# Output bias of the last column block's second row tile moved into the accumulation on the tensor engine, with the closing statistics and gain reading PSUM directly

A Trainium2 kernel in raw Bass, reviewed for correctness before it was run.

## The reference

~~~python
import jax, jax.numpy as jnp
from jax import lax
import numpy as np
D_MODEL = 2048
BATCH = 1
SEQ = 256
DEPTH = 2
N_MIXERS = 2
N_HEADS = 16
HEAD_DIM = D_MODEL // N_HEADS
ATTN_WIDTH = N_HEADS * HEAD_DIM
MOBA_BLOCK = 256
MOBA_TOPK = 3
Q_CHUNK = 8
ROPE_THETA = 10000.0
CONV_WIDTH = D_MODEL
CONV_K = 31
RMS_EPS = 1e-6
LN_EPS = 1e-5
NEG = -1e30
N_ATTN_LAYERS = (DEPTH + 1) // 2
N_CONV_LAYERS = DEPTH // 2
kernel_name = "hybrid_moba_conformer_sandwich"
def rms_norm(x, g):
    xf = x.astype(jnp.float32)
    y = xf * lax.rsqrt(jnp.mean(xf * xf, axis=-1, keepdims=True) + RMS_EPS)
    return (y * g.astype(jnp.float32)).astype(x.dtype)
def layer_norm(x, g, b):
    xf = x.astype(jnp.float32)
    mu = jnp.mean(xf, axis=-1, keepdims=True)
    var = jnp.mean(jnp.square(xf - mu), axis=-1, keepdims=True)
    y = (xf - mu) * lax.rsqrt(var + LN_EPS)
    return (y * g.astype(jnp.float32) + b.astype(jnp.float32)).astype(x.dtype)
def apply_rope(t):
    s, d = t.shape[2], t.shape[3]
    half = d // 2
    inv_freq = 1.0 / (ROPE_THETA ** (jnp.arange(half, dtype=jnp.float32) * 2.0 / d))
    ang = jnp.arange(s, dtype=jnp.float32)[:, None] * inv_freq[None, :]
    cos, sin = jnp.cos(ang), jnp.sin(ang)
    tf = t.astype(jnp.float32)
    t1, t2 = tf[..., :half], tf[..., half:]
    return jnp.concatenate([t1 * cos - t2 * sin, t2 * cos + t1 * sin], axis=-1).astype(t.dtype)
def moba_attention(q, k, v):
    b, h, s, d = q.shape
    nb = -(-s // MOBA_BLOCK)
    pad = nb * MOBA_BLOCK - s
    kp = jnp.pad(k, ((0, 0), (0, 0), (0, pad), (0, 0)))
    vp = jnp.pad(v, ((0, 0), (0, 0), (0, pad), (0, 0)))
    k_blk = kp.reshape(b, h, nb, MOBA_BLOCK, d)
    v_blk = vp.reshape(b, h, nb, MOBA_BLOCK, d)
    k_mean = jnp.mean(k_blk.astype(jnp.float32), axis=3)
    scale = d ** -0.5
    q_blk = jnp.arange(s) // MOBA_BLOCK
    gate = jnp.einsum('bhsd,bhnd->bhsn', q.astype(jnp.float32), k_mean)
    past = jnp.arange(nb)[None, :] < q_blk[:, None]
    gate = jnp.where(past, gate, NEG)
    kk = min(MOBA_TOPK, nb)
    _, sel = lax.top_k(gate, kk)
    sel_valid = sel < q_blk[:, None]
    b_idx = jnp.arange(b)[:, None, None, None]
    h_idx = jnp.arange(h)[None, :, None, None]
    n_chunks = s // Q_CHUNK
    def chunk(c):
        start = c * Q_CHUNK
        qc = lax.dynamic_slice_in_dim(q, start, Q_CHUNK, axis=2)
        selc = lax.dynamic_slice_in_dim(sel, start, Q_CHUNK, axis=2)
        validc = lax.dynamic_slice_in_dim(sel_valid, start, Q_CHUNK, axis=2)
        j = start // MOBA_BLOCK
        k_own = lax.dynamic_index_in_dim(k_blk, j, axis=2, keepdims=False)
        v_own = lax.dynamic_index_in_dim(v_blk, j, axis=2, keepdims=False)
        k_sel = k_blk[b_idx, h_idx, selc]
        v_sel = v_blk[b_idx, h_idx, selc]
        s_own = jnp.einsum('bhqd,bhkd->bhqk', qc, k_own).astype(jnp.float32) * scale
        s_sel = jnp.einsum('bhqd,bhqnkd->bhqnk', qc, k_sel).astype(jnp.float32) * scale
        qpos = start + jnp.arange(Q_CHUNK)
        kpos = j * MOBA_BLOCK + jnp.arange(MOBA_BLOCK)
        s_own = jnp.where(kpos[None, :] <= qpos[:, None], s_own, NEG)
        s_sel = jnp.where(validc[..., None], s_sel, NEG)
        scores = jnp.concatenate(
            [s_own, s_sel.reshape(b, h, Q_CHUNK, kk * MOBA_BLOCK)], axis=-1)
        p = jax.nn.softmax(scores, axis=-1).astype(v.dtype)
        p_own = p[..., :MOBA_BLOCK]
        p_sel = p[..., MOBA_BLOCK:].reshape(b, h, Q_CHUNK, kk, MOBA_BLOCK)
        return (jnp.einsum('bhqk,bhkd->bhqd', p_own, v_own)
                + jnp.einsum('bhqnk,bhqnkd->bhqd', p_sel, v_sel))
    outs = lax.map(chunk, jnp.arange(n_chunks))
    return outs.transpose(1, 2, 0, 3, 4).reshape(b, h, s, d)
def moba_mixer(hn, w_in, w_out):
    b, s, _ = hn.shape
    proj = hn @ w_in
    q, k, v, z = jnp.split(proj, 4, axis=-1)
    to_heads = lambda t: t.reshape(b, s, N_HEADS, HEAD_DIM).transpose(0, 2, 1, 3)
    q, k, v = apply_rope(to_heads(q)), apply_rope(to_heads(k)), to_heads(v)
    o = moba_attention(q, k, v).transpose(0, 2, 1, 3).reshape(b, s, ATTN_WIDTH)
    return (o * jax.nn.silu(z)) @ w_out
def conformer_mixer(hn, w_in, b_in, w_dw, b_dw, ln_g, ln_b, w_out, b_out):
    proj = hn @ w_in
    ab = proj[..., :2 * CONV_WIDTH] + b_in
    z = proj[..., 2 * CONV_WIDTH:]
    a, g = jnp.split(ab, 2, axis=-1)
    u = a * jax.nn.sigmoid(g)
    u = lax.conv_general_dilated(
        u, w_dw[:, None, :].astype(u.dtype), window_strides=(1,),
        padding=((CONV_K - 1, 0),), dimension_numbers=('NWC', 'WIO', 'NWC'),
        feature_group_count=CONV_WIDTH) + b_dw
    u = jax.nn.silu(layer_norm(u, ln_g, ln_b))
    return (u * jax.nn.silu(z)) @ w_out + b_out
def setup_inputs(seed: int = 0) -> dict:
    key = jax.random.key(seed)
    ks = jax.random.split(key, 16)
    f32 = jnp.float32
    nrm = lambda k, shape, scale: jax.random.normal(k, shape, f32) * scale
    return {
        "x": nrm(ks[0], (BATCH, SEQ, D_MODEL), 1.0),
        "pre_norm_g": 1.0 + nrm(ks[1], (DEPTH, D_MODEL), 0.05),
        "post_norm_g": 1.0 + nrm(ks[2], (DEPTH, D_MODEL), 0.05),
        "attn_w_in": nrm(ks[3], (N_ATTN_LAYERS, D_MODEL, 4 * ATTN_WIDTH), D_MODEL ** -0.5),
        "attn_w_out": nrm(ks[4], (N_ATTN_LAYERS, ATTN_WIDTH, D_MODEL), ATTN_WIDTH ** -0.5),
        "conv_w_in": nrm(ks[5], (N_CONV_LAYERS, D_MODEL, 3 * CONV_WIDTH), D_MODEL ** -0.5),
        "conv_b_in": nrm(ks[6], (N_CONV_LAYERS, 2 * CONV_WIDTH), 0.02),
        "conv_w_dw": nrm(ks[7], (N_CONV_LAYERS, CONV_K, CONV_WIDTH), CONV_K ** -0.5),
        "conv_b_dw": nrm(ks[8], (N_CONV_LAYERS, CONV_WIDTH), 0.02),
        "conv_ln_g": 1.0 + nrm(ks[9], (N_CONV_LAYERS, CONV_WIDTH), 0.05),
        "conv_ln_b": nrm(ks[10], (N_CONV_LAYERS, CONV_WIDTH), 0.02),
        "conv_w_out": nrm(ks[11], (N_CONV_LAYERS, CONV_WIDTH, D_MODEL), CONV_WIDTH ** -0.5),
        "conv_b_out": nrm(ks[12], (N_CONV_LAYERS, D_MODEL), 0.02),
    }
def reference(x, pre_norm_g, post_norm_g, attn_w_in, attn_w_out, conv_w_in, conv_b_in,
              conv_w_dw, conv_b_dw, conv_ln_g, conv_ln_b, conv_w_out, conv_b_out):
    for i in range(DEPTH):
        hn = rms_norm(x, pre_norm_g[i])
        li = i // N_MIXERS
        if i % N_MIXERS == 0:
            y = moba_mixer(hn, attn_w_in[li], attn_w_out[li])
        else:
            y = conformer_mixer(hn, conv_w_in[li], conv_b_in[li], conv_w_dw[li], conv_b_dw[li],
                                conv_ln_g[li], conv_ln_b[li], conv_w_out[li], conv_b_out[li])
        x = x + rms_norm(y, post_norm_g[i])
    return x
_drawn_inputs = setup_inputs
def setup_inputs(seed=0):
    import zlib
    import numpy as np
    out = dict(_drawn_inputs(seed))
    spreads = {}
    factors = {'conv_b_in': 4.332, 'conv_ln_b': 4.847}
    for name, (base, spread) in spreads.items():
        noise = np.random.default_rng([zlib.crc32(name.encode()), seed]).standard_normal(out[name].shape)
        drawn = base * np.exp(spread * noise) if base else spread * noise
        out[name] = __import__('jax').numpy.asarray(drawn.astype(out[name].dtype))
    for name, factor in factors.items():
        out[name] = (out[name] * factor).astype(out[name].dtype)
    return out
~~~

## The kernel before

This version passed the check below.

Parts that the change does not touch are left out, as marked.

~~~python
import numpy as np
from contextlib import ExitStack
import concourse.bass as bass
from concourse import mybir
P = 128
SEQ = 256
D = 2048
MT = SEQ // P
KT = D // P
NCOL = 512
SL_K = 2
SLICES = KT // SL_K
RING = 4
LOADS = 4
G = 4
NG = D // NCOL
HALF = 64
TAPS = 31
PAD = TAPS - 1
UW = PAD + SEQ
SCALE = float(P) ** -0.5
RMS_EPS = 1e-6
LN_EPS = 1e-5
S_QKVZ = 0
S_OUT0 = S_QKVZ + 4 * NG * SLICES
S_AG = S_OUT0 + NG * SLICES
S_Z = S_AG + 2 * NG * SLICES
S_OUT1 = S_Z + NG * SLICES
V_PRE0, V_PRE1, V_BA, V_BG, V_BDW, V_LNG, V_LNB = range(0, 7 * KT, KT)
NPRE = 2 * KT
NVEC = 5 * KT
ROOT_AT = 27
STAT_AT = 25
ROWS_AT = (7, 9, 11, 23)
LEAD = 2
SPLIT_AFTER = ((), (), (2,), (3,), (4, 5), (6,), (7, 8), (9,))
FINE = 2
SQUARES_AFTER = (1, 2, 3, 5)
STAGED = 4
OUT_PARTS = ([slice(c, c + NCOL) for c in range(0, D, NCOL)],
             [slice(0, 768), slice(768, 1408), slice(1408, 1792), slice(1792, D)])
BLK = 32
BIASED_AT = {(0, 20): 1, (1, 14): 2, (2, 9): 3, (3, 5): 4, (4, 2): 5, (4, 26): 6, (5, 22): 7}
GLU_AT = {(0, 25): 1, (1, 19): 2, (2, 14): 3, (3, 10): 4, (4, 7): 5, (5, 1): 6, (5, 27): 7}
# ... lines 45 to 48 left out
FINAL_AT = (0, 4, 8, 10)
SILU_AT = (1, 6)
# ... lines 51 to 54 left out
TURN_Q, TURN_K = 15, 24
SCORES_AT = 26
TURN_P, VALUES_AT, GATE_ROWS_AT, TURN_U, SPLIT_U = 2, 4, 7, 8, 13
DW_ROWS = TAPS * KT // 4
def build(nc, x, pre_g, post_g, w_in0, w_out0, w_in1, b_in, w_dw, b_dw, ln_g, ln_b, w_out1, b_out,
          rope_cos, rope_sin, identity, causal, out):
    f32, f32r = mybir.dt.float32, mybir.dt.float32r
    ALU, ACT, AX = mybir.AluOpType, mybir.ActivationFunctionType, mybir.AxisListType
    ctx = ExitStack()
    with ctx:
        def sem(name):
            return ctx.enter_context(nc.semaphore(name))
        arena = ctx.enter_context(nc.sbuf_tensor("arena", [P, 207 * 256], f32))
        KB = 1024
# ... lines 69 to 81 left out
        A = 80 * KB
# ... lines 83 to 85 left out
        B = 112 * KB
# ... lines 87 to 90 left out
        z_row1 = at("z_row1", B + 16 * KB, [P, MT, D])
        y1 = at("y1", B, [P, MT, D])
        zT = at("zT", B, [P, KT - G, SEQ])
        gpost1 = at("gpost1", A + 16 * KB, [P, D])
        bout = at("bout", A + 24 * KB, [P, D])
        Dr = 144 * KB
        q_row = at("q_row", Dr, [P, MT, NCOL])
# ... lines 98 to 102 left out
        junk0 = at("junk0", Dr + 12 * KB, [P, NCOL])
        y0 = at("y0", Dr, [P, MT, D])
        ag_row = at("ag_row", Dr, [P, 2, MT, NCOL])
        sig = at("sig", Dr + 8 * KB, [P, 2, 2, SEQ])
        u_pad = at("u_pad", Dr + 12 * KB, [P, KT, UW])
        junk2 = at("junk2", B, [P, NCOL])
        yg1 = at("yg1", A, [P, MT, D])
        vT_hi = at("vT_hi", Dr, [P, KT, SEQ], f32r)
        vT_lo = at("vT_lo", Dr + 16 * KB, [P, KT, SEQ], f32r)
        C = 176 * KB
        v_row = at("v_row", C, [P, MT, NCOL])
        z_row = at("z_row", C + 4 * KB, [P, MT, NCOL])
        u_row = at("u_row", C + 8 * KB, [P, MT, NCOL])
        pT = at("pT", C + 12 * KB, [P, G, 3 * P])
        cT = at("cT", C, [P, KT, SEQ])
        uT = at("uT", C + 27 * KB, [P, G, SEQ])
        junk1 = at("junk1", C + 16 * KB, [P, NCOL])
        vec_rows = at("vec_rows", C, [NVEC, P])
        dw_rows = at("dw_rows", C + 512, [DW_ROWS, 4, P])
        pre_rows = at("pre_rows", C + 2 * KB + 512, [NPRE, P])
        vec = at("vec", C + 20 * KB, [P, NPRE + NVEC])
        taps = at("taps", C + 20 * KB + 512, [P, TAPS * KT])
        cos_t = at("cos_t", C + 22 * KB + 512, [P, MT, P])
        sin_t = at("sin_t", C + 23 * KB + 512, [P, MT, P])
        ident = at("ident", C + 24 * KB + 512, [P, P])
        mask = at("mask", C + 25 * KB, [P, P])
        small = at("small", C + 25 * KB + 512, [P, 128])
        idle = at("idle", C + 26 * KB + 512, [P, P], mybir.dt.bfloat16)
        ssq = small[:, 2:10].rearrange("p (m n) -> p m n", m=MT)
        mean_sq = small[:, 10:12]
        mean_sum = small[:, 0:2]
        mean_part = small[:, 110:112]
        w_first = [(at(f"w_first_hi{i}", off, [P, SL_K, NCOL], f32r), at(f"w_first_lo{i}", off + 4 * KB, [P, SL_K, NCOL], f32r))
                   for i, off in enumerate((C, C + 8 * KB, Dr + 16 * KB, Dr + 24 * KB))]
        rms = [small[:, 12 + 2 * i:14 + 2 * i] for i in range(4)]
        row_max = small[:, 20:28].rearrange("p (h m) -> p h m", h=G)
        neg_max = small[:, 28:36].rearrange("p (h m) -> p h m", h=G)
        row_sum = small[:, 36:44].rearrange("p (h m) -> p h m", h=G)
        inv_sum = small[:, 44:52].rearrange("p (h m) -> p h m", h=G)
        bn = small[:, 52:100].rearrange("p (m n s) -> p m n s", m=MT, n=NG)
        mv = small[:, 100:104].rearrange("p (m s) -> p m s", m=MT)
        rstd = small[:, 104:106]
        var_eps = small[:, 106:108]
        m_half = small[:, 108:110]
        acc = ctx.enter_context(nc.psum_tensor("acc", [P, 2, MT, NCOL], f32))
        X = [ctx.enter_context(nc.psum_tensor(f"X{i}", [P, NCOL], f32)) for i in range(4)]
        raw_ready = [sem(f"raw_ready{i}") for i in range(LOADS)]
        hi_ready = [sem(f"hi_ready{i}") for i in range(RING)]
        lo_ready = [sem(f"lo_ready{i}") for i in range(RING)]
# ... lines 152 to 168 left out
        gpost0_in = sem("gpost0_in")
        bcast1_in = sem("bcast1_in")
        vec_T = sem("vec_T")
        vec_ready = sem("vec_ready")
# ... lines 173 to 175 left out
        xlo_ready = sem("xlo_ready")
        ssq_ready = sem("ssq_ready")
        ms_ready = sem("ms_ready")
        rms_ready = sem("rms_ready")
# ... lines 180 to 199 left out
        tap_ready = sem("tap_ready")
        conv_step = sem("conv_step")
        conv_done = sem("conv_done")
        masked = sem("masked")
        cR_done = sem("cR_done")
        c_ready = sem("c_ready")
        bn_ready = sem("bn_ready")
        mv_ready = sem("mv_ready")
        var_ready = sem("var_ready")
        rstd_ready = sem("rstd_ready")
        stat_ready = sem("stat_ready")
        centred = sem("centred")
        norm_ready = sem("norm_ready")
        zT_done = sem("zT_done")
        z_turned = sem("z_turned")
        silu_ready = sem("silu_ready")
        t_ready = sem("t_ready")
        vhi_ready, vlo_ready = sem("vhi_ready"), sem("vlo_ready")
        y_ready = sem("y_ready")
        yg_ready = sem("yg_ready")
        o_ready = sem("o_ready")
        row0_done = sem("row0_done")
        part_ready = sem("part_ready")
        row1_done = sem("row1_done")
        stored = sem("stored")
        def conv_bank(e):
            return X[1 + e % 2]
        def out0_bank(n, m):
            return X[2 + m][:] if n == 2 else acc[:, n % 2, m]
        block = ctx.enter_context(nc.Block())
        def cols(w):
            return w.rearrange("(t p) n -> p t n", p=P)
        def rounds(first, it, per, s):
            in_loop = first == S_AG and not isinstance(it, int)
            shift = RING if in_loop or first + s >= S_AG + RING else 0
            return it * (per // RING) + (first + s - shift) // RING + 1
        def apart(first, it, s):
            return first == S_AG and isinstance(it, int) and it == 0 and s < RING
        def hi_of(first, it, s):
            return w_first[s][0][:] if apart(first, it, s) else w_hi[:, s % RING]
        def lo_of(first, it, s):
            return w_first[s][1][:] if apart(first, it, s) else w_lo[:, s % RING]
        def units(h, m):
            return SLICES + (RING * m + h + 1 if h < RING else RING + h + 1)
        def x_chunk(h):
            return h if h < 4 else 2 + h // 2
        def of_tile(t, even, pair, count):
            return (even, t // 2 + 1) if t % 2 == 0 else (pair, count)
        def loaded(first, it, per, s):
# ... lines 249 to 253 left out
        def _(sp):
# ... lines 255 to 266 left out
            def x_load(first, last):
                c = slice(first * SEQ, (last + 1) * SEQ)
                sp.dma_start(xrow[:, :, c], xv[:, :, c]).then_inc(x_in[x_chunk(first)], 16)
            def w_load(n, first, last, done):
                k = 2 * SL_K * n
                sp.dma_start(raw[:, n, first:last + 1], wv[:, k + first:k + last + 1, 0:NCOL]).then_inc(done, 16)
            sp.dma_start(ident[:], identity).then_inc(ident_in, 16)
            x_load(0, 0)
            w_load(0, 0, 0, tile_in[0])
# ... lines 276 to 301 left out
            for j in range(16):
                n, part = OUT0_ORDER[2 * j]
                load(S_OUT0, 0, 32, j, w_out0[0], n * NCOL, part // 2)
                if j == 3:
                    sp.wait_ge(w_used[RING - 1], rounds(S_OUT0, 0, 0, -1))
                    sp.dma_start(gpost0[:], post_g[0:1].to_broadcast([P, D])).then_inc(gpost0_in, 16)
            def pair_load(i, j):
                    u = S_AG // 2 + j
# ... lines 310 to 323 left out
            for j in range(8):
                pair_load(0, j)
                if j == 6:
                    sp.wait_ge(w_used[RING - 1], rounds(S_OUT0, 0, 0, 4 * SLICES - 1))
                    sp.dma_start(brow[:], b_in[0:1].to_broadcast([P, 2 * D])).then_inc(bias_in, 16)
            with sp.Fori(1, NG) as i:
                for j in range(8):
# ... lines 331 to 334 left out
            for j in range(16):
                n, part = OUT1_ORDER[2 * j]
                load(S_OUT1, 0, 32, j, w_out1[0], n * NCOL, part // 2)
                if j == 5:
                    sp.wait_ge(w_used[RING - 1], rounds(S_OUT1, 0, 0, -1))
                    sp.dma_start(gpost1[:], post_g[1:2].to_broadcast([P, D])).then_inc(bcast1_in, 16)
                    sp.dma_start(bout[:], b_out[0:1].to_broadcast([P, D])).then_inc(bcast1_in, 16)
            ov = out.rearrange("b (m p) n -> p (b m) n", p=P)
            n = 0
# ... lines 344 to 350 left out
        def _(pe):
            def row_products(first, s, m, hi, lo):
                par = ((first + s) // SLICES) % 2
                a, rows = acc[:, par, m], slice(m * P, (m + 1) * P)
# ... lines 355 to 360 left out
                return last
            def slice_products(first, it, per, s, hi, lo, place=None, banks=None):
                slot = s % RING
                block_no, part = place or (s // SLICES, s % SLICES)
# ... lines 365 to 388 left out
            def acc_free(b):
# ... lines 390 to 394 left out
                if o >= 32:
                    pe.wait_ge(y_ready, MT * (o - 31))
            def input_T(layer, h):
                if layer == 0:
# ... lines 399 to 467 left out
            pe.wait_ge(pre_in, 16)
            nc.tensor.transpose(X[3][:, 0:NPRE], pre_rows[:], ident[0:NPRE, 0:NPRE]).then_inc(vec_T, 1)
            keep_clock(3)
            input_T(0, 0)
# ... lines 472 to 529 left out
            for s in last_slices:
                pe.wait_ge(lo_ready[s % RING], rounds(S_OUT0, 0, 0, s))
                last = row_products(S_OUT0, s, 0, uT_hi, uT_lo)
            last.then_inc(row0_done, 1)
            for s in last_slices:
                if s == last_slices[-1]:
# ... lines 536 to 587 left out
            def conv_rows(j):
# ... lines 589 to 593 left out
                for m in range(MT):
                    for c in range(G):
                        last = nc.tensor.transpose(X[3 - 3 * m][:, c * P:(c + 1) * P],
                                                   cT[:, G * j + c, m * P:(m + 1) * P], ident[:])
                    last.then_inc(cR_done, 1)
            def statistics_wide():
                pe.wait_ge(rstd_ready, 1)
                for i, stat in enumerate((mv[:, :, 0], rstd)):
                    for m in range(MT):
                        last = nc.tensor.matmul(X[1][:, i * SEQ + m * P:i * SEQ + (m + 1) * P],
                                                stat[:, m:m + 1].to_broadcast([P, P]), ident[:],
                                                start=True, stop=True)
                last.then_inc(stat_ready, 1)
# ... lines 607 to 611 left out
            for s in range(4 * SLICES):
# ... lines 613 to 615 left out
                if s == 3:
                    conv_input_pair(2 * NG - 1, 1, False)
                if s in ROWS_AT:
                    conv_rows(ROWS_AT.index(s))
                if s == STAT_AT:
                    statistics_wide()
            for s in range(4 * SLICES):
                n, part = OUT1_ORDER[s]
                if part == 0:
                    acc_free(32 + n)
                if n == 0 and part % 2 == 0:
                    pe.wait_ge(vlo_ready, part // 2 + 1)
                if s < 4 * SLICES - RING:
                    slice_products(S_OUT1, 0, 0, s, vT_hi, vT_lo, (n, part))
                if s == 1:
                    last_gate_T()
            def last_products(m):
                for s in range(4 * SLICES - RING, 4 * SLICES):
                    slot = s % RING
                    pe.wait_ge(lo_ready[slot], rounds(S_OUT1, 0, 0, s))
                    for i in range(SL_K):
                        k = SL_K * (s % SLICES) + i
                        rows = slice(m * P, (m + 1) * P)
                        a = acc[:, 1, m]
                        nc.tensor.matmul(a, vT_hi[:, k, rows], w_hi[:, slot, i], start=False, stop=False)
                        nc.tensor.matmul(a, vT_hi[:, k, rows], w_lo[:, slot, i], start=False, stop=False)
                        last = nc.tensor.matmul(a, vT_lo[:, k, rows], w_hi[:, slot, i], start=False,
                                                stop=(k == KT - 1))
                return last
            last_products(0).then_inc(row0_done, 1)
            last_products(1).then_inc(row1_done, 1)
        @block.scalar
        def _(act):
            def high(first, it, per, s):
                u = first // 2 + s // 2
                slot = s % RING
                if isinstance(it, int) and first + it == 0 and s == 2:
                    act.wait_ge(half_in, 16)
                else:
                    act.wait_ge(raw_ready[u % LOADS], loaded(first, it, per, s))
                half = s % 2
                if apart(first, it, s):
                    nc.scalar.activation(w_first[s][0][:], raw[:, u % LOADS, 2 * half:2 * half + 2], ACT.Copy
                                         ).then_inc(first_hi[s], 1)
                    return
                if first or not isinstance(it, int) or it or s >= RING:
                    act.wait_ge(w_used[slot], rounds(first, it, per, s) - 1)
                nc.scalar.activation(w_hi[:, slot], raw[:, u % LOADS, 2 * half:2 * half + 2], ACT.Copy
                                     ).then_inc(hi_ready[slot], 1)
            def block_rows(first, it, per, s, dst, scale, func=ACT.Copy):
                act.wait_ge(w_used[RING - 1], rounds(first, it, per, s))
                par = ((first + s) // SLICES) % 2
                for m in range(MT):
                    last = nc.scalar.activation(dst[:, m], acc[:, par, m], func, scale=scale[:, m:m + 1])
                last.then_inc(rows_out, 1)
            def row_high(h, m):
# ... lines 672 to 674 left out
                for c in range(2):
                    t = 2 * h + c
                    last = nc.scalar.activation(
                        xT_hi[:, t, m * P:(m + 1) * P], X[h % 4][:, c * SEQ + m * P:c * SEQ + (m + 1) * P], ACT.Copy,
                        scale=vec[:, V_PRE1 + t:V_PRE1 + t + 1])
                last.then_inc(xhi_ready, 1)
            def input_high(layer, n, vcol):
                act.wait_ge(xT_done, units(n, 1) if layer else n + 1)
                for c in range(2):
                    t = 2 * n + c
                    last = nc.scalar.activation(
                        xT_hi[:, t], X[n % 4][:, c * SEQ:(c + 1) * SEQ], ACT.Copy,
                        scale=vec[:, vcol + t:vcol + t + 1])
                last.then_inc(xhi_ready, 1)
            def squares(junk, row, m, n, before):
                if before:
                    act.wait_ge(ssq_ready, before)
                nc.scalar.activation(junk, row, ACT.Square, accum_out=ssq[:, m, n:n + 1]).then_inc(ssq_ready, 1)
            act.dma_start(pre_rows[:], pre_g.rearrange("l (t c) -> (l t) c", c=P)).then_inc(pre_in, 16)
            act.wait_ge(vec_T, 1)
            nc.scalar.activation(vec[:, 0:NPRE], X[3][:, 0:NPRE], ACT.Copy).then_inc(vec_ready, 1)
            act.wait_ge(vec_ready, 1)
            def input_squares(junk, n, m, before):
# ... lines 698 to 751 left out
            def group(g, first):
                for s in range(SLICES + LEAD if first else 0, 4 * SLICES):
# ... lines 754 to 756 left out
                    if s == 12 and first:
                        act.wait_ge(vec_T, 2)
                        nc.scalar.activation(vec[:, NPRE:NPRE + NVEC], X[1][:, 0:NVEC], ACT.Copy)
                        nc.scalar.activation(taps[:], X[0][:, 0:TAPS * KT], ACT.Copy).then_inc(vec_ready, 1)
                    if s == 11:
                        if first:
# ... lines 763 to 777 left out
            def out0_squares(n):
                for m in range(MT):
                    if n == NG - 1 and m == 0:
                        act.wait_ge(row0_done, 1)
                    else:
                        act.wait_ge(w_used[OUT0_LAST[n] % RING], rounds(S_OUT0, 0, 0, OUT0_LAST[n]))
                    squares(junk1[:], out0_bank(n, m), m, n, 8 + MT * n + m)
                    if n == NG - 1 and m == 0:
                        row_high(0, 0)
                        row_high(1, 0)
                act.wait_ge(ssq_ready, 8 + MT * (n + 1))
                act.sem_inc(rows_out, 1)
            for s in range(4 * SLICES):
# ... lines 791 to 831 left out
            def first_taps(e):
# ... lines 833 to 835 left out
                for c in range(2):
                    last = nc.scalar.activation(u_pad[:, 2 * e + c, PAD:UW], X[0][:, c * SEQ:(c + 1) * SEQ], ACT.Copy)
                last.then_inc(upad_ready, 1)
                act.wait_ge(upad_ready, e + 1)
# ... lines 840 to 857 left out
                                                bias=vec[:, V_LNB + t:V_LNB + t + 1])
                last.then_inc(silu_ready, 1)
            def final_high(n):
                act.wait_ge(t_ready, n + 1)
                nc.scalar.activation(vT_hi[:, 4 * n:4 * n + 4], cT[:, 4 * n:4 * n + 4], ACT.Copy).then_inc(vhi_ready, 1)
            for s in range(4 * SLICES):
                high(S_Z, 0, 0, s)
                if s == 4:
                    sigmoids(2 * NG - 1)
                if s == 7:
                    first_taps(2 * NG - 1)
                if s % SLICES == 3 and s > SLICES:
                    n = s // SLICES - 1
                    block_rows(S_Z, 0, 0, 8 * n + 7, z_row1[:, :, n * NCOL:(n + 1) * NCOL], rms[2], ACT.Silu)
                for j in range(NG - 1):
                    for m in range(MT):
                        if s == ROWS_AT[j] + 3:
                            act.wait_ge(cR_done, MT * j + m + 1)
                            nc.scalar.activation(c_row[:, m, j * NCOL:(j + 1) * NCOL], X[3 - 3 * m][:], ACT.Copy
                                                 ).then_inc(c_ready, 1)
                if s in (30, 31):
                    affine_silu(s - 30)
            def out1_squares(n):
                for m in range(MT):
                    act.wait_ge(y_ready, MT * n + m + 1)
                    squares(junk1[:], y1[:, m, n * NCOL:(n + 1) * NCOL], m, n, 24 + MT * n + m)
            for s in range(4 * SLICES):
                high(S_OUT1, 0, 0, s)
                if s == 3:
                    block_rows(S_Z, 0, 0, 31, z_row1[:, :, 3 * NCOL:4 * NCOL], rms[2], ACT.Silu)
                if s in FINAL_AT:
                    final_high(FINAL_AT.index(s))
                if s in SILU_AT:
                    affine_silu(2 + SILU_AT.index(s))
                if s in (18, 20, 28):
                    out1_squares((18, 20, 28).index(s))
            out1_squares(NG - 1)
        @block.vector
        def _(dve):
            def low(first, it, per, s):
                u = first // 2 + s // 2
                slot = s % RING
                half = s % 2
                if apart(first, it, s):
                    dve.wait_ge(first_hi[s], 1)
                else:
                    dve.wait_ge(hi_ready[slot], rounds(first, it, per, s))
                nc.vector.tensor_tensor(lo_of(first, it, s), raw[:, u % LOADS, 2 * half:2 * half + 2],
                                        hi_of(first, it, s).bitcast(f32), ALU.subtract
                                        ).then_inc(first_lo[s] if apart(first, it, s) else lo_ready[slot], 1)
            def row_low(h, m):
                dve.wait_ge(xhi_ready, units(h, m))
                for c in range(2):
                    t, rows = 2 * h + c, slice(m * P, (m + 1) * P)
                    last = nc.vector.scalar_tensor_tensor(
                        out=xT_lo[:, t, rows], in0=X[h % 4][:, c * SEQ + m * P:c * SEQ + (m + 1) * P],
                        scalar=vec[:, V_PRE1 + t:V_PRE1 + t + 1], in1=xT_hi[:, t, rows].bitcast(f32),
                        op0=ALU.mult, op1=ALU.subtract)
                last.then_inc(xlo_ready, 1)
            def input_low(layer, n, vcol):
                dve.wait_ge(xhi_ready, units(n, 1) if layer else n + 1)
                for c in range(2):
                    t = 2 * n + c
                    last = nc.vector.scalar_tensor_tensor(
                        out=xT_lo[:, t], in0=X[n % 4][:, c * SEQ:(c + 1) * SEQ],
                        scalar=vec[:, vcol + t:vcol + t + 1], in1=xT_hi[:, t].bitcast(f32),
                        op0=ALU.mult, op1=ALU.subtract)
                last.then_inc(xlo_ready, 1)
            def mean_square(first):
                nc.vector.tensor_scalar(mean_sq, first, 1.0 / D, RMS_EPS, ALU.mult, ALU.add).then_inc(ms_ready, 1)
            def mean_of_parts(ready, count):
                dve.wait_ge(ssq_ready, ready)
                nc.vector.reduce_sum(mean_sum, ssq, AX.X).then_inc(sum_ready, 1)
                dve.wait_ge(sum_ready, count)
                mean_square(mean_sum)
            def tile_low(t):
                h, c = t // 2, t % 2
                if t == 0:
                    dve.wait_ge(vec_ready, 1)
                    dve.wait_ge(tile_T, 1)
                    nc.vector.tensor_scalar(xT_hi[:, 0], X[0][:, 0:SEQ], vec[:, V_PRE0:V_PRE0 + 1], None, ALU.mult
                                            ).then_inc(tile_xhi, 1)
                ready, n = of_tile(t, tile_xhi, xhi_ready, h + 1)
                dve.wait_ge(ready, n)
                nc.vector.scalar_tensor_tensor(
                    out=xT_lo[:, t], in0=X[t][:, 0:SEQ], scalar=vec[:, V_PRE0 + t:V_PRE0 + t + 1],
                    in1=xT_hi[:, t].bitcast(f32), op0=ALU.mult, op1=ALU.subtract
                    ).then_inc(xlo_ready if c else tile_xlo, 1)
                ready, n = of_tile(t, tile_whi, hi_ready[h], 1)
# ... lines 947 to 1015 left out
            def maxima(g, h):
                dve.wait_ge(s_done, G * g + h + 1)
                diagonal = X[h][:].rearrange("p (i t k) -> p i t k", i=2, t=2)[:, :, 0]
                nc.vector.tensor_tensor(diagonal, diagonal, mask[:].rearrange("p (i k) -> p i k", i=1)
                                        .to_broadcast([P, 2, P]), ALU.add).then_inc(masked, 1)
                dve.wait_ge(masked, G * g + h + 1)
                nc.vector.reduce_max(row_max[:, h, 0:1], X[h][:, 0:P], AX.X)
# ... lines 1023 to 1047 left out
            def out0_rows(n, ms=(0, 1)):
                if n == 0:
                    dve.wait_ge(gpost0_in, 16)
                for m in ms:
                    dve.wait_ge(ssq_ready, 8 + MT * n + m + 1)
                    c = slice(n * NCOL, (n + 1) * NCOL)
                    last = nc.vector.tensor_tensor(y0[:, m, c], out0_bank(n, m), gpost0[:, c], ALU.mult)
# ... lines 1055 to 1064 left out
            def mean_but_last(ready, count):
                dve.wait_ge(ssq_ready, ready)
                nc.vector.reduce_sum(mean_sum, ssq[:, :, 0:NG - 1], AX.X).then_inc(sum_ready, 1)
                dve.wait_ge(sum_ready, count)
                nc.vector.tensor_scalar(mean_part, mean_sum, 1.0 / D, RMS_EPS, ALU.mult, ALU.add
                                        ).then_inc(part_ready, 1)
            def mean_with_last(ready, part):
                dve.wait_ge(ssq_ready, ready)
                dve.wait_ge(part_ready, part)
                nc.vector.scalar_tensor_tensor(out=mean_sq, in0=ssq[:, :, NG - 1], scalar=1.0 / D, in1=mean_part,
                                               op0=ALU.mult, op1=ALU.add).then_inc(ms_ready, 1)
            mean_but_last(14, 2)
            def residual(c, r, y, done):
# ... lines 1078 to 1082 left out
            def row_mean(m):
                dve.wait_ge(ssq_ready, 15 + m)
                dve.wait_ge(part_ready, 1)
                nc.vector.scalar_tensor_tensor(out=mean_sq[:, m:m + 1], in0=ssq[:, m, NG - 1:NG], scalar=1.0 / D,
                                               in1=mean_part[:, m:m + 1], op0=ALU.mult, op1=ALU.add
                                               ).then_inc(ms_ready, 1)
            def row_residual(m, hs):
                for h in hs:
                    c = slice(h * SEQ, (h + 1) * SEQ)
                    nc.vector.scalar_tensor_tensor(
                        out=xrow[:, m, c], in0=y0[:, m, c], scalar=rms[1][:, m:m + 1], in1=xrow[:, m, c],
                        op0=ALU.mult, op1=ALU.add).then_inc(x1_ready[m], 1)
            row_mean(0)
            out0_rows(NG - 1, (0,))
# ... lines 1097 to 1137 left out
            def glu(e):
                dve.wait_ge(sig_ready, e + 1)
                a = ag_row[:, e % 2, :, 0:SEQ]
                nc.vector.tensor_tensor(a, a, sig[:, e % 2], ALU.mult).then_inc(glu_ready, 1)
            def conv_tap(h, c, k):
                part = conv_bank(h)[:, c * SEQ:(c + 1) * SEQ]
# ... lines 1144 to 1185 left out
            dve.wait_ge(mv_ready, MT)
            nc.vector.tensor_scalar(var_eps, mv[:, :, 1], LN_EPS, None, ALU.add).then_inc(var_ready, 1)
            def normalise(n):
                wide = [X[1][:, i * SEQ:(i + 1) * SEQ].rearrange("p (o r) -> p o r", o=1).to_broadcast([P, 4, SEQ])
                        for i in range(2)]
                c = cT[:, 4 * n:4 * n + 4]
                dve.wait_ge(stat_ready, 1)
                nc.vector.tensor_tensor(c, c, wide[0], ALU.subtract).then_inc(centred, 1)
                dve.wait_ge(centred, n + 1)
                nc.vector.tensor_tensor(c, c, wide[1], ALU.mult).then_inc(norm_ready, 1)
            def gate(n):
                dve.wait_ge(silu_ready, n + 1)
                if n < NG - 1:
                    dve.wait_ge(z_turned, 4 * (n + 1))
                    c = cT[:, 4 * n:4 * n + 4]
                    last = nc.vector.tensor_tensor(c, c, zT[:, 4 * n:4 * n + 4], ALU.mult)
                else:
                    dve.wait_ge(zT_done, 1)
                    for b in range(2):
                        c = cT[:, 4 * n + 2 * b:4 * n + 2 * b + 2]
                        last = nc.vector.tensor_tensor(c, c, X[2 + b][:].rearrange("p (t r) -> p t r", t=2), ALU.mult)
                last.then_inc(t_ready, 1)
            def final_low(n):
                dve.wait_ge(vhi_ready, n + 1)
                nc.vector.tensor_tensor(vT_lo[:, 4 * n:4 * n + 4], cT[:, 4 * n:4 * n + 4],
                                        vT_hi[:, 4 * n:4 * n + 4].bitcast(f32), ALU.subtract).then_inc(vlo_ready, 1)
            turn_gate(0, (2, 3))
            turn_gate(1, (0,))
            normalise(0)
            normalise(1)
            turn_gate(1, (1,))
            gate(0)
            normalise(2)
            final_low(0)
            turn_gate(1, (2, 3))
            gate(1)
            normalise(3)
            final_low(1)
            turn_gate(2, range(4))
            gate(2)
            gate(3)
            final_low(2)
            final_low(3)
            def out1_biased(n, m):
                if n == NG - 1:
                    if m == 0:
                        dve.wait_ge(row0_done, 2)
                    else:
                        dve.wait_ge(row1_done, 1)
                else:
                    dve.wait_ge(w_used[OUT1_LAST[n] % RING], rounds(S_OUT1, 0, 0, OUT1_LAST[n]))
                if n == 0:
                    dve.wait_ge(bcast1_in, 32)
                c = slice(n * NCOL, (n + 1) * NCOL)
                nc.vector.tensor_tensor(y1[:, m, c], acc[:, n % 2, m], bout[:, c], ALU.add).then_inc(y_ready, 1)
            def out1_gained(n, m):
                dve.wait_ge(y_ready, MT * n + m + 1)
                c = slice(n * NCOL, (n + 1) * NCOL)
                nc.vector.tensor_tensor(yg1[:, m, c], y1[:, m, c], gpost1[:, c], ALU.mult).then_inc(yg_ready, 1)
            for s in range(OUT1_POOL, 4 * SLICES):
                low(S_OUT1, 0, 0, s)
                if s in (17, 19, 27):
                    n = (17, 19, 27).index(s)
                    for m in range(MT):
                        out1_biased(n, m)
                    for m in range(MT):
                        out1_gained(n, m)
            mean_but_last(30, 4)
            out1_biased(NG - 1, 0)
            out1_gained(NG - 1, 0)
            def last_residual(m, c):
                nc.vector.scalar_tensor_tensor(
                    out=xrow[:, m, c], in0=yg1[:, m, c], scalar=rms[3][:, m:m + 1], in1=xrow[:, m, c],
                    op0=ALU.mult, op1=ALU.add).then_inc(o_ready, 1)
            def last_mean(ready, m):
                dve.wait_ge(ssq_ready, ready)
                dve.wait_ge(part_ready, 2)
                nc.vector.scalar_tensor_tensor(out=mean_sq[:, m:m + 1], in0=ssq[:, m, NG - 1:NG], scalar=1.0 / D,
                                               in1=mean_part[:, m:m + 1], op0=ALU.mult, op1=ALU.add
                                               ).then_inc(ms_ready, 1)
            last_mean(31, 0)
            dve.wait_ge(rms_ready, 5)
            dve.wait_ge(yg_ready, MT * (NG - 1) + 1)
            for c in OUT_PARTS[0]:
                last_residual(0, c)
            out1_biased(NG - 1, 1)
            out1_gained(NG - 1, 1)
            last_mean(32, 1)
            dve.wait_ge(rms_ready, 6)
            dve.wait_ge(yg_ready, MT * NG)
            for c in OUT_PARTS[1]:
                last_residual(1, c)
        @block.gpsimd
        def _(pool):
            nc.gpsimd.memset(idle[:], 0.0).then_inc(const_set, 1)
            nc.gpsimd.memset(m_half, -0.5).then_inc(const_set, 1)
            pool.wait_ge(const_set, 2)
            def inverse_root(out_, in_, power, ready, count, done):
                pool.wait_ge(ready, count)
                nc.gpsimd.tensor_tensor(out_, in_, power, ALU.pow).then_inc(done, 1)
            inverse_root(rms[0], mean_sq, m_half, ms_ready, 1, rms_ready)
            pool.wait_ge(rope_in, 48)
            def rotate(row, block_no, steps):
                pool.wait_ge(rows_out, block_no)
                for m in range(MT):
                    v = row[:, m].rearrange("p (h d) -> p h d", h=G)
                    t = rope_t[:, m].rearrange("p (h d) -> p h d", h=G)
                    for a in range(2):
                        o = slice(a * HALF, (a + 1) * HALF)
                        w = slice((1 - a) * HALF, (2 - a) * HALF)
                        last = nc.gpsimd.tensor_tensor(
                            t[:, :, o], v[:, :, w], sin_t[:, m:m + 1, o].to_broadcast([P, G, HALF]), ALU.mult)
                last.then_inc(rope_step, 1)
                pool.wait_ge(rope_step, steps + 1)
                for m in range(MT):
                    v = row[:, m].rearrange("p (h d) -> p h d", h=G)
                    last = nc.gpsimd.tensor_tensor(v, v, cos_t[:, m:m + 1, :].to_broadcast([P, G, P]), ALU.mult)
                last.then_inc(rope_step, 1)
                pool.wait_ge(rope_step, steps + 2)
                last = nc.gpsimd.tensor_tensor(row[:], row[:], rope_t[:], ALU.add)
                last.then_inc(rope_step, 1)
            with pool.Fori(0, NG) as g:
# ... lines 1308 to 1310 left out
            def low(first, it, per, s):
# ... lines 1312 to 1315 left out
                nc.gpsimd.tensor_tensor(w_lo[:, slot], raw[:, u % LOADS, 2 * half:2 * half + 2],
                                        w_hi[:, slot].bitcast(f32), ALU.subtract).then_inc(lo_ready[slot], 1)
            for m in range(MT):
                inverse_root(rms[1][:, m:m + 1], mean_sq[:, m:m + 1], m_half[:, m:m + 1], ms_ready, 2 + m, rms_ready)
# ... lines 1320 to 1335 left out
_ROPE_THETA = 10000.0
def kernel(x, pre_norm_g, post_norm_g, attn_w_in, attn_w_out, conv_w_in, conv_b_in, conv_w_dw, conv_b_dw,
# ... lines 1338 to 1352 left out
    for name, value in ins.items():
        a = np.ascontiguousarray(value)
        arrays[f"in_{name}"] = a
        args[name] = nc.dram_tensor(f"in_{name}", a.shape, mybir.dt.from_np(a.dtype), kind="ExternalInput").ap()
    args["out"] = nc.dram_tensor("out", (1, SEQ, D), mybir.dt.float32, kind="ExternalOutput").ap()
# ... lines 1358 to 1361 left out
~~~

## The change

The change shortens the tail after the last matmul. For the last 512 columns of the second row tile, the output bias is split into a rounded high part and a low remainder, held on partitions 0–31 and 32–63, and added by one 64-row float32r matmul into the open accumulation group. The finished bank then already holds the biased result. The Scalar engine squares it straight from PSUM and the Vector engine multiplies it by the gain, with no separate bias-add pass through SBUF.

~~~diff
--- before.py
+++ after.py
@@ -123,8 +123,10 @@
         vec = at("vec", C + 20 * KB, [P, NPRE + NVEC])
         taps = at("taps", C + 20 * KB + 512, [P, TAPS * KT])
         cos_t = at("cos_t", C + 22 * KB + 512, [P, MT, P])
         sin_t = at("sin_t", C + 23 * KB + 512, [P, MT, P])
+        bias_parts = at("bias_parts", C + 22 * KB + 512, [P, NCOL], f32r)
+        pick = at("pick", C + 25 * KB, [P, P], f32r)
         ident = at("ident", C + 24 * KB + 512, [P, P])
         mask = at("mask", C + 25 * KB, [P, P])
         small = at("small", C + 25 * KB + 512, [P, 128])
         idle = at("idle", C + 26 * KB + 512, [P, P], mybir.dt.bfloat16)
@@ -220,8 +222,9 @@
         o_ready = sem("o_ready")
         row0_done = sem("row0_done")
         part_ready = sem("part_ready")
         row1_done = sem("row1_done")
+        bias_hi_set, bias_set = sem("bias_hi_set"), sem("bias_set")
         stored = sem("stored")
         def conv_bank(e):
             return X[1 + e % 2]
         def out0_bank(n, m):
@@ -642,8 +645,10 @@
                         last = nc.tensor.matmul(a, vT_lo[:, k, rows], w_hi[:, slot, i], start=False,
                                                 stop=(k == KT - 1))
                 return last
             last_products(0).then_inc(row0_done, 1)
+            pe.wait_ge(bias_set, 2)
+            nc.tensor.matmul(acc[:, 1, 1], pick[0:2 * BLK], bias_parts[0:2 * BLK], start=False, stop=False)
             last_products(1).then_inc(row1_done, 1)
         @block.scalar
         def _(act):
             def high(first, it, per, s):
@@ -878,10 +883,15 @@
                 if s in (30, 31):
                     affine_silu(s - 30)
             def out1_squares(n):
                 for m in range(MT):
-                    act.wait_ge(y_ready, MT * n + m + 1)
-                    squares(junk1[:], y1[:, m, n * NCOL:(n + 1) * NCOL], m, n, 24 + MT * n + m)
+                    if n == NG - 1 and m == 1:
+                        act.wait_ge(row1_done, 1)
+                        y = acc[:, 1, 1]
+                    else:
+                        act.wait_ge(y_ready, MT * n + m + 1)
+                        y = y1[:, m, n * NCOL:(n + 1) * NCOL]
+                    squares(junk1[:], y, m, n, 24 + MT * n + m)
             for s in range(4 * SLICES):
                 high(S_OUT1, 0, 0, s)
                 if s == 3:
                     block_rows(S_Z, 0, 0, 31, z_row1[:, :, 3 * NCOL:4 * NCOL], rms[2], ACT.Silu)
@@ -890,8 +900,12 @@
                 if s in SILU_AT:
                     affine_silu(2 + SILU_AT.index(s))
                 if s in (18, 20, 28):
                     out1_squares((18, 20, 28).index(s))
+                if s == 18:
+                    act.wait_ge(bcast1_in, 32)
+                    nc.scalar.activation(bias_parts[0:2 * BLK], bout[0:2 * BLK, (NG - 1) * NCOL:NG * NCOL], ACT.Copy
+                                         ).then_inc(bias_hi_set, 1)
             out1_squares(NG - 1)
         @block.vector
         def _(dve):
             def low(first, it, per, s):
@@ -1227,30 +1241,41 @@
             final_low(2)
             final_low(3)
             def out1_biased(n, m):
                 if n == NG - 1:
-                    if m == 0:
-                        dve.wait_ge(row0_done, 2)
-                    else:
-                        dve.wait_ge(row1_done, 1)
+                    dve.wait_ge(row0_done, 2)
                 else:
                     dve.wait_ge(w_used[OUT1_LAST[n] % RING], rounds(S_OUT1, 0, 0, OUT1_LAST[n]))
                 if n == 0:
                     dve.wait_ge(bcast1_in, 32)
                 c = slice(n * NCOL, (n + 1) * NCOL)
                 nc.vector.tensor_tensor(y1[:, m, c], acc[:, n % 2, m], bout[:, c], ALU.add).then_inc(y_ready, 1)
             def out1_gained(n, m):
-                dve.wait_ge(y_ready, MT * n + m + 1)
                 c = slice(n * NCOL, (n + 1) * NCOL)
-                nc.vector.tensor_tensor(yg1[:, m, c], y1[:, m, c], gpost1[:, c], ALU.mult).then_inc(yg_ready, 1)
+                if n == NG - 1 and m == 1:
+                    dve.wait_ge(ssq_ready, 32)
+                    y = acc[:, 1, 1]
+                else:
+                    dve.wait_ge(y_ready, MT * n + m + 1)
+                    y = y1[:, m, c]
+                nc.vector.tensor_tensor(yg1[:, m, c], y, gpost1[:, c], ALU.mult).then_inc(yg_ready, 1)
+            def bias_product_parts():
+                dve.wait_ge(bias_hi_set, 1)
+                lo = slice(BLK, 2 * BLK)
+                nc.vector.tensor_tensor(bias_parts[lo], bout[lo, (NG - 1) * NCOL:NG * NCOL],
+                                        bias_parts[lo].bitcast(f32), ALU.subtract).then_inc(bias_set, 1)
+                one = [ident[0:2 * BLK, b:b + 1].to_broadcast([2 * BLK, P]) for b in (0, BLK)]
+                nc.vector.tensor_tensor(pick[0:2 * BLK], one[0], one[1], ALU.add).then_inc(bias_set, 1)
             for s in range(OUT1_POOL, 4 * SLICES):
                 low(S_OUT1, 0, 0, s)
                 if s in (17, 19, 27):
                     n = (17, 19, 27).index(s)
                     for m in range(MT):
                         out1_biased(n, m)
                     for m in range(MT):
                         out1_gained(n, m)
+                    if n == 1:
+                        bias_product_parts()
             mean_but_last(30, 4)
             out1_biased(NG - 1, 0)
             out1_gained(NG - 1, 0)
             def last_residual(m, c):
@@ -1267,11 +1292,10 @@
             dve.wait_ge(rms_ready, 5)
             dve.wait_ge(yg_ready, MT * (NG - 1) + 1)
             for c in OUT_PARTS[0]:
                 last_residual(0, c)
-            out1_biased(NG - 1, 1)
+            last_mean(32, 1)
             out1_gained(NG - 1, 1)
-            last_mean(32, 1)
             dve.wait_ge(rms_ready, 6)
             dve.wait_ge(yg_ready, MT * NG)
             for c in OUT_PARTS[1]:
                 last_residual(1, c)
~~~

## The check

The check is the build for the chip, then a run in the instruction-level simulator with its race detector on. The run must end, and the outputs must be finite and agree with the reference within bounds. The ways it can end:

A. it passes
B. a data race: two accesses to the same memory (SBUF, PSUM or DRAM) that nothing orders, a PSUM bank conflict among them
C. a semaphore race: a wait that different increments can meet, or an increment or clear that is not ordered with a wait and can change what the wait sees
D. deadlock or hang: instructions wait on each other for ever, whether the build finds the cycle, the simulator stops, or the run times out
E. NaN or inf turns up in an output or on the way
F. wrong values: finite, but they differ from the reference by more than the check allows
G. a read of memory that was never written or still holds another tile's data, or an access out of bounds
H. the build refuses the kernel: no space, an operand or instruction that the hardware rules do not allow, or a check of the builder such as low-precision accumulation
I. the chip stops the program with an error

## The review, before the run

**Placement.** `bias_parts` is 512 × 4 B = 2 KB at C+22.5 KB. It covers exactly `cos_t` and `sin_t` and ends at C+24.5 KB, where `ident` starts. `pick` is 512 B at C+25 KB, exactly `mask`, and ends where `small` starts. `taps` ends at about C+22.44 KB, and `cT` and `junk1` end by C+18 KB.
- The rope tables are last read in `rotate`. Pool waits on `rope_step` for those reads before the final add, long before the second layer.
- `mask` is last read by DVE in `maxima`, followed by its own wait on `masked`. DVE is also the engine that writes `pick`.

**Bias operands.** ACT writes `bias_parts[0:2 * BLK]` after `act.wait_ge(bcast1_in, 32)`, which needs both 16-count DMAs. DVE waits `bias_hi_set` and rewrites partitions 32–63 in place as `bout` minus high. Both SBUF inputs and the output start at partition 32, so they share a quadrant. `pick` is ident column 0 plus column 32, so rows 0 and 32 are ones and the rest are zeros. The product is high[0] + low[32], the full bias on every output row. All 64 rows of both operands are written, so no NaN enters. Both are written as f32r.

**PE.** `pe.wait_ge(bias_set, 2)` needs both DVE increments, and DVE has already waited for ACT. The matmul has K=64, M=128, N=512 and both operands start at partition 0. `start=False, stop=False` falls between the n=3 slice products already issued and `last_products(1)`, which closes the group with `stop=(k == KT - 1)`. The bank has been opened, so its written-bits are set and the product is added. DVE meanwhile reads `acc[:, 1, 0]`, a different bank.

**Deadlock.** DVE reaches `bias_product_parts` after `low(19)`, which needs ACT's `high(19)`. ACT issues the bias copy at s==18, before that. ACT at s==18 needs y_ready 2, which DVE gives at s==17. PE waits for `bias_set` only at its end. No cycle appears.

**Counts.**
- `y_ready` now ends at 7. Visible waits need at most 7: `acc_free` uses small counts from earlier blocks, and ACT's m=0 square and DVE's gain wait for 7. The old waits for 8 are both replaced.
- `row1_done` is waited at 1, by ACT instead of DVE.
- `ssq_ready` for (n=3, m=1) waits 31 and raises to 32. `last_mean(32, 1)` and the gain wait for 32.
- `yg_ready` still reaches 8. `ms_ready` keeps the order 5, 6 that Pool and `rms_ready` follow.

**PSUM at the tail.** ACT reads `acc[:, 1, 1]` after `row1_done`. DVE reads it after ssq_ready 32, so after ACT's read and transitively after PE. The PSUM page of the Trainium skill says that two engines on one bank and quadrant collide even when both only read; this chain keeps them apart.

**Lost ordering.** ACT's last square no longer waits for DVE's y_ready 8, so it may write `ssq[:, 1, 3]` while `last_mean(31, 0)` reads `ssq[:, 0, 3:4]`. These are different words. `mean_but_last` reads columns 0–2 before the y_ready 7 increment that ACT has waited for. `junk1` is reused only after ssq_ready 31.

**Readers of y1.** The unwritten last part of `y1[:, 1]` has no visible reader. Squares and gain use PSUM, and the residual uses `yg1`.

**Numerics.** High plus low keeps the bias far more exact than one f32r rounding, matching the split used for the weights. The gain and squares use the same biased value as before.

Least trust goes to the reused `cos_t`/`mask` space and the 64-row f32r matmul inside a 128-row accumulation group. The first is ordered and the second is a legal shape with matching operands.

Chances: A 89%, B 3%, C 1%, D 2%, E 1%, F 1%, G 1%, H 2%, I 0%.

Forecast: A

## The result

The version passed the check.

## An earlier try

An earlier version of this change failed with a data race:

~~~text
PsumBankConflict: PSUM bank conflict (core 0): Activation READ(acc) and the earlier DVE READ(acc) both use PSUM bank 3, partitions 0-31, and nothing orders them: the earlier instruction is DVE instruction #1230 and engine Activation is only synchronized with DVE instructions through #1223. Two engines may not access one 2048-byte PSUM bank within the same 32-partition quadrant at the same time, reads included and whether or not their bytes overlap (here partitions 0-127 on DVE and 0-127 on Activation): the bank is one single-ported RAM per partition and the hardware does not arbitrate. On trn2 the NEFF runs to completion and NRT reports TRAINIUM_NC_ERROR_TYPE_PSUM_COLLISION (NRT_EXEC_COMPLETED_WITH_ERR, code 1004), a colliding read can return corrupted data and a colliding Activation or DVE write is mostly dropped; measured for every pairing of a PE write, an Activation read or write and a DVE read or write in one block, clean across quadrants and across banks. Order the two with a semaphore wait, or put them on different banks. (neuron-cc's scheduler fences such pairs, in a pass concourse does not run; Tile serializes the accesses to each PSUM bank.)
[cut]
~~~

From that version to this one:

~~~diff
--- before.py
+++ after.py
@@ -1246,19 +1246,19 @@
                 else:
                     dve.wait_ge(w_used[OUT1_LAST[n] % RING], rounds(S_OUT1, 0, 0, OUT1_LAST[n]))
                 if n == 0:
                     dve.wait_ge(bcast1_in, 32)
                 c = slice(n * NCOL, (n + 1) * NCOL)
                 nc.vector.tensor_tensor(y1[:, m, c], acc[:, n % 2, m], bout[:, c], ALU.add).then_inc(y_ready, 1)
             def out1_gained(n, m):
                 c = slice(n * NCOL, (n + 1) * NCOL)
                 if n == NG - 1 and m == 1:
-                    dve.wait_ge(row1_done, 1)
+                    dve.wait_ge(ssq_ready, 32)
                     y = acc[:, 1, 1]
                 else:
                     dve.wait_ge(y_ready, MT * n + m + 1)
                     y = y1[:, m, c]
                 nc.vector.tensor_tensor(yg1[:, m, c], y, gpost1[:, c], ALU.mult).then_inc(yg_ready, 1)
             def bias_product_parts():
                 dve.wait_ge(bias_hi_set, 1)
                 lo = slice(BLK, 2 * BLK)
                 nc.vector.tensor_tensor(bias_parts[lo], bout[lo, (NG - 1) * NCOL:NG * NCOL],
@@ -1287,20 +1287,20 @@
                 dve.wait_ge(part_ready, 2)
                 nc.vector.scalar_tensor_tensor(out=mean_sq[:, m:m + 1], in0=ssq[:, m, NG - 1:NG], scalar=1.0 / D,
                                                in1=mean_part[:, m:m + 1], op0=ALU.mult, op1=ALU.add
                                                ).then_inc(ms_ready, 1)
             last_mean(31, 0)
             dve.wait_ge(rms_ready, 5)
             dve.wait_ge(yg_ready, MT * (NG - 1) + 1)
             for c in OUT_PARTS[0]:
                 last_residual(0, c)
+            last_mean(32, 1)
             out1_gained(NG - 1, 1)
-            last_mean(32, 1)
             dve.wait_ge(rms_ready, 6)
             dve.wait_ge(yg_ready, MT * NG)
             for c in OUT_PARTS[1]:
                 last_residual(1, c)
         @block.gpsimd
         def _(pool):
             nc.gpsimd.memset(idle[:], 0.0).then_inc(const_set, 1)
             nc.gpsimd.memset(m_half, -0.5).then_inc(const_set, 1)
             pool.wait_ge(const_set, 2)
~~~

## Which parts matter

Each of these was run through the same check:

- the change without its part at lines 894 to 1234 (from `out1_squares(NG - 1)`) of the kernel before: deadlocked ("DeadlockException: Deadlock detected! / simulate(): machine quiescent with 55 timeline(s) still parked — deadlock: /   core 0 I-3351: parked on DeviceAcquire { device: Engine { engine: PE, component: WAIT_STAGE }, role: OTHER, parts: DeviceParts { mask: 65535, mode: 0 } }")

## Why

**The shared PSUM bank.** `acc[:, 1, 1]` now has three users at the tail.
- PE fills it and signals `last_products(1).then_inc(row1_done, 1)`.
- ACT squares it after `act.wait_ge(row1_done, 1)`.
- DVE multiplies it by the gain after `dve.wait_ge(ssq_ready, 32)`. The square itself raises that semaphore to 32, because `squares` waits for 31 first.

So the three run in the order PE, ACT, DVE.

The earlier try decides how much this matters. There the gain waited for `row1_done`, the same event that releases ACT. Both engines then read the bank with nothing between them, and the check reported "Activation READ(acc) and the earlier DVE READ(acc) both use PSUM bank 3". Both accesses are reads; on PSUM that is enough for a conflict.

The repair changed the wait and also moved `last_mean(32, 1)` ahead of the gain. By the code either would order the reads, since `last_mean` also makes DVE wait for `ssq_ready` 32. No run separates the two.

**The bias hand-over.** ACT's copy of the bias is the only increment of `bias_hi_set`. On DVE, `bias_product_parts` runs in trip s == 19, where n == 1, after `low(19)` and before `low(20)`. It begins with `dve.wait_ge(bias_hi_set, 1)`. ACT issues the copy in trip 18, before `high(19)`, so the increment is never behind something that DVE still owes.

The run without the part at lines 894 to 1234 shows the dependence. That part holds the ACT copy, and the run deadlocked. By the code, DVE stays at its wait and no instruction can satisfy it. The later `low` calls and both `bias_set` increments follow that wait, so PE starves too. The printed line shows an instruction parked on acquiring PE's WAIT_STAGE, but not which wait holds it up. The part also holds the edit to `out1_biased`, which the code gives no reason to blame.

Moving the copy to ACT's trip 28 should also deadlock. `high(24)` needs PE to release slice 20, PE needs `low(20)`, and `low(20)` comes after DVE's wait (not run).

**The accumulation.** The bias matmul uses `start=False, stop=False` and sits between slices already accumulated and `last_products(1)`, whose last product closes the group. With `start=True` it would overwrite the partial sum with the bias (not run).

**The values.** `pick` is ident column 0 plus column 32, so only rows 0 and 32 are one. The product adds the high part from partition 0 and the remainder from partition 32. Leaving out column `BLK` would keep only the rounded high part (not run).

**The counts.** `y_ready` now ends at 7. The gain and ACT's first square of the last block wait for 7 at most. `acc_free` could ask for 8 only if o were 35. PE would then wait, before the last block, for results of that block, and the version before would have hung. So it asks for less.

**Reused space.** `bias_parts` lies exactly over `cos_t` and `sin_t`, and `pick` over `mask`. Pool's `pool.wait_ge(rope_step, steps + 2)` finishes the table reads. The chain from there to ACT runs partly through lines left out. The pass shows that the race detector accepted it, not which semaphore carries it.

**Not settled.** No run isolates the matmul's placement, `pick`, or the in-place subtraction. No time is shown, so the shorter tail is unproven.

## On a chip

The pass leaves open how the chip rounds the float32r high and low parts and whether the tail becomes shorter; nothing shown measures either. The PSUM page of the Trainium skill says the hardware does not arbitrate two engines on one bank and quadrant, so on a chip the order of the two closing reads of `acc[:, 1, 1]` rests on DVE's waits for `ssq_ready` 32 in the code.

## The review in hindsight

The forecast was right. The deciding step was "DVE reads it after ssq_ready 32, so after ACT's read and transitively after PE", joined to the remark that two reads of one bank and quadrant still collide. The earlier try failed at exactly this place, so the review had found the fragile wait.

The deadlock paragraph was right as well. It put ACT's copy in trip 18 before `high(19)` and DVE's need for it after `low(19)`. The run with that copy left out deadlocked, which agrees; its one printed line shows only an instruction parked at PE, and DVE's dependence follows from the code.

Two points were argued more loosely than the rest. For the rope tables the review wrote "long before the second layer"; distance in the program is not an order between Pool and ACT. The visible part that counts is `pool.wait_ge(rope_step, steps + 2)`, and the remaining links lie partly in lines left out. For `acc_free` it wrote "uses small counts from earlier blocks" without an argument. A visible one exists: a wait for 8 would have made PE wait for its own last block, and the version before passed. Both conclusions agree with the pass.

## What to carry to other kernels

When a change makes a second engine read a PSUM bank directly, check reader against reader as well as reader against writer: reads by two engines of one bank and quadrant, released by the same producer semaphore and ordered by nothing else, are a bank conflict. Let the second reader wait for a semaphore count that the first reader's own read raises on completion. When a new hand-over is placed inside in-order loops on several engines, confirm that its increment is present and comes before any work that its waiter still owes the producer.
